# A change to a kernel

A Trainium2 kernel in Tile. Each change is traced through the code before it is run; then its result is given, and at the end why.

## The inputs

From the reference program:

~~~python
D_MODEL = 2048
BATCH = 1
SEQ = 256
DEPTH = 2
CHUNK = 64
Q_BLOCK = 128
HEAD_DIM = 128
EPS = 1e-6
NEG = -1e30
A_HEADS = D_MODEL // (2 * HEAD_DIM)
A_LEFT_CHUNKS = 8
A_BAND = (A_LEFT_CHUNKS + 1) * CHUNK
A_REL_CLIP = 128
B_HEADS = D_MODEL // (4 * HEAD_DIM)
B_V_DIM = 2 * HEAD_DIM
C_HEADS = D_MODEL // HEAD_DIM
C_LATENT = D_MODEL // 8
IDX_HEADS = 8
IDX_DIM = 64
IDX_TOPK = 256
T5_BUCKETS = 32
T5_MAX_DIST = 128
T5_HEADS = B_HEADS + C_HEADS
D_FF = ((8 * D_MODEL + 3 * 256 - 1) // (3 * 256)) * 256
A_W = A_HEADS * HEAD_DIM
B_QK_W = B_HEADS * 2 * HEAD_DIM
B_V_W = B_HEADS * B_V_DIM
EVEN_PROJ = 3 * A_W + 2 * B_QK_W + B_V_W
EVEN_MIX = A_W + B_V_W
C_Q_W = C_HEADS * HEAD_DIM
ODD_PROJ = C_Q_W + C_LATENT + IDX_HEADS * IDX_DIM + IDX_DIM + IDX_HEADS
N_EVEN = (DEPTH + 1) // 2
N_ODD = DEPTH // 2
kernel_name = 'hybrid_chunk_causal_encoder'
_drawn_inputs = setup_inputs
def setup_inputs(seed: int = 0) -> dict:
    key = jax.random.key(seed)
    ks = jax.random.split(key, 20)
    def nrm(k, shape, scale):
        return jax.random.normal(k, shape, jnp.float32) * scale
    return {
        'x': nrm(ks[0], (BATCH, SEQ, D_MODEL), 1.0),
        'attn_norm': 1.0 + nrm(ks[1], (DEPTH, D_MODEL), 0.01),
        'ffn_norm': 1.0 + nrm(ks[2], (DEPTH, D_MODEL), 0.01),
        'final_norm': 1.0 + nrm(ks[3], (D_MODEL,), 0.01),
        't5_table': nrm(ks[4], (T5_BUCKETS, T5_HEADS), 0.5),
        'even_w_in': nrm(ks[5], (N_EVEN, D_MODEL, EVEN_PROJ), D_MODEL ** -0.5),
        'even_w_out': nrm(ks[6], (N_EVEN, EVEN_MIX, D_MODEL), EVEN_MIX ** -0.5),
        'a_rel_bias': nrm(ks[7], (N_EVEN, 2 * A_REL_CLIP + 1, A_HEADS), 0.5),
        'b_lambda': nrm(ks[8], (N_EVEN, 4, HEAD_DIM), 0.1),
        'b_subln': 1.0 + nrm(ks[9], (N_EVEN, B_V_DIM), 0.01),
        'odd_w_in': nrm(ks[10], (N_ODD, D_MODEL, ODD_PROJ), D_MODEL ** -0.5),
        'c_kv_norm': 1.0 + nrm(ks[11], (N_ODD, C_LATENT), 0.01),
        'c_w_uk': nrm(ks[12], (N_ODD, C_HEADS, C_LATENT, HEAD_DIM), C_LATENT ** -0.5),
        'c_w_uv': nrm(ks[13], (N_ODD, C_HEADS, C_LATENT, HEAD_DIM), C_LATENT ** -0.5),
        'odd_w_out': nrm(ks[14], (N_ODD, C_Q_W, D_MODEL), C_Q_W ** -0.5),
        'w_gate': nrm(ks[15], (DEPTH, D_MODEL, D_FF), D_MODEL ** -0.5),
        'w_up': nrm(ks[16], (DEPTH, D_MODEL, D_FF), D_MODEL ** -0.5),
        'w_down': nrm(ks[17], (DEPTH, D_FF, D_MODEL), D_FF ** -0.5),
    }
def setup_inputs(seed=0):
    import zlib
    import numpy as np
    out = dict(_drawn_inputs(seed))
    spreads = {}
    factors = {'ffn_norm': 3.185, 'final_norm': 34.533, 'b_subln': 3.899, 'c_kv_norm': 22.427}
    for name, (base, spread) in spreads.items():
        noise = np.random.default_rng([zlib.crc32(name.encode()), seed]).standard_normal(out[name].shape)
        drawn = base * np.exp(spread * noise) if base else spread * noise
        out[name] = __import__('jax').numpy.asarray(drawn.astype(out[name].dtype))
    for name, factor in factors.items():
        out[name] = (out[name] * factor).astype(out[name].dtype)
    return out
~~~

## The kernel

This version passes the check below. Parts that the changes do not touch are left out, as marked.

~~~python
# ... lines 1 to 5 stand in the diff
import concourse.tile as tile
from concourse import mybir
from concourse.masks import make_identity
from concourse._compat import with_exitstack
F32 = mybir.dt.float32
F32R = mybir.dt.float32r
AF = mybir.ActivationFunctionType
ALU = mybir.AluOpType
PSUM = bass.MemoryType.PSUM
DRAM = bass.MemoryType.DRAM
P = 128
S = 256
D = 2048
KT = D // P
DFF = 5632
FT = DFF // P
EPS = 1e-6
NEG = -1e30
MARK = -3e38
HD = 128
A_HEADS, B_HEADS, C_HEADS = 8, 4, 16
C_LAT = 256
IDX_HEADS, IDX_DIM = 8, 64
K_SEL = 64
LAM_INIT = 0.8 - 0.6 * math.exp(-0.3 * 0)
FW = 384
@with_exitstack
def encoder_kernel(
# ... lines 34 to 40 stand in the diff
    arel: bass.AP,
    blam: bass.AP,
    w_ein: bass.AP,
    w_eout: bass.AP,
    w_oq: bass.AP,
    w_oi: bass.AP,
    w_ox: bass.AP,
    w_uk: bass.AP,
    w_uv: bass.AP,
    w_oout: bass.AP,
    w_gate: bass.AP,
    w_up: bass.AP,
    w_down: bass.AP,
    outT: bass.AP,
):
    nc = tc.nc
    scale = HD ** -0.5
    const = ctx.enter_context(tc.tile_pool(name="const", bufs=1))
    wpool = ctx.enter_context(tc.tile_pool(name="wpool", bufs=1))
    small = ctx.enter_context(tc.tile_pool(name="small", bufs=2))
    dram = ctx.enter_context(tc.tile_pool(name="dram", bufs=1, space=DRAM))
    psum = ctx.enter_context(tc.tile_pool(name="psum", bufs=8, space=PSUM))
    xt = const.tile([P, KT, S], F32, name="xt")
    xs = const.tile([P, KT, 2, S], F32R, name="xs")
    gc = const.tile([P, 84], F32, name="gc")
    ident = const.tile([P, P], F32, name="ident")
# ... lines 67 to 72 stand in the diff
    QUADS = (2, 3, 0, 1)
    def even_groups(quad):
        return (quad, 2 + quad, 4 + quad) if quad < 2 else (4 + quad, 6 + quad, 8 + quad)
    def ffn_sources(layer):
        for g in range(FT // 4):
            yield from (w_gate[layer, g, k] for k in range(KT // 2))
            yield from (w_up[layer, g, k] for k in range(KT // 2))
        for g in range(4):
            yield from (w_down[layer, g, k] for k in range(FT // 2))
    def sources():
        for quad in QUADS:
            for g in even_groups(quad):
                yield from (w_ein[g, k] for k in range(KT // 2))
        for g in range(4):
            yield from (w_eout[g, k] for k in OUT0)
        yield from ffn_sources(0)
        yield from (w_ox[k] for k in range(KT // 2))
        yield from (w_oi[k] for k in range(KT // 2))
        for quad in range(4):
            yield w_uk[quad]
            yield w_uv[quad]
            yield from (w_oq[quad, k] for k in range(KT // 2))
        for g in range(4):
            yield from (w_oout[g, k] for k in range(KT // 2))
# ... lines 97 to 114 stand in the diff
        while len(ahead) < 3:
            n = len(ahead)
            load_w()
            if len(ahead) == n:
                break
        return ahead.popleft()
    steps = deque()
    def pump(n=1):
        for _ in range(n):
            while steps:
                try:
                    next(steps[0])
                    break
                except StopIteration:
                    steps.popleft()
    def drain():
        while steps:
            pump()
# ... lines 133 to 136 left out
    def mm(out, a, b, start, stop):
        nc.tensor.matmul(out, a, b, start=start, stop=stop, skip_group_check=True)
    def mm3(out, a, b, start, stop):
        (ah, al), (bh, bl) = a, b
        mm(out, ah, bh, start, False)
        mm(out, ah, bl, False, False)
        mm(out, al, bh, False, stop)
    def gemm_t(act, nk, order=None, wide=False, last=0, done=None):
        banks = [bank([P, 2, S], f"acc{i}") for i in range(4 if wide else 2)]
        order = list(range(nk // 2)) if order is None else order
        def tile_products(n, j, i, w):
            wh, wo = w
            c = slice(j * 512 + n * P, j * 512 + (n + 1) * P)
            kt = 2 * order[i] + j
            first, stop = i == 0 and j == 0, i == len(order) - 1 and j == 1
            if wide:
                mm(banks[n], wh[:, c], act[:, kt], first, False)
                mm(banks[n][:, 1, :], wo[:, c], act[:, kt, 0, :], False, stop)
            else:
                mm3(banks[n // 2][:, n % 2, :], (wh[:, c], wo[:, c]), (act[:, kt, 0, :], act[:, kt, 1, :]),
                    first and n % 2 == 0, stop)
        for i in range(len(order) - last):
            w = next_w()
            for n in range(4):
                for j in range(2):
                    tile_products(n, j, i, w)
                if n % 2:
# ... lines 164 to 175 stand in the diff
        for k2 in range(nk // 2):
            wh, wo = next_w()
            for b in range(2):
                for j in range(2):
                    h, l = lhs(2 * k2 + j)
                    t = slice(b * P, (b + 1) * P)
                    c = slice(j * 512, (j + 1) * 512)
                    mm3(banks[b], (h[:, t], l[:, t]), (wh[:, c], wo[:, c]),
                        k2 == 0 and j == 0, k2 == nk // 2 - 1 and j == 1)
                pump()
        return banks
    def xpair(kt):
        return xs[:, kt, 0, :], xs[:, kt, 1, :]
    def rows_of(col, name):
        p = bank([P, 512], name)
        for b in range(2):
            mm(p[:, b * P:(b + 1) * P], col[:, b:b + 1].to_broadcast([P, P]), ident, b == 0, True)
        return p[:, :S]
    def rstd(total, n, name):
        v = small.tile([P, 2], F32, name=name + "v", tag="rv", bufs=3)
        nc.vector.tensor_scalar(out=v, in0=total, scalar1=1.0 / n, scalar2=EPS, op0=ALU.mult, op1=ALU.add)
        r = small.tile([P, 2], F32, name=name + "r", tag="rc", bufs=4)
        nc.gpsimd.tensor_tensor(out=r, in0=v, in1=mhalf, op=ALU.pow)
# ... lines 199 to 206 stand in the diff
        p = rows_of(st["r"], name + "p")
# ... lines 208 to 217 stand in the diff
        yield
    def bc2(t):
        return t[:, None, :].to_broadcast([P, 2, S])
    def normalize_tiles(t0, n, gi):
        for t in range(t0, t0 + n):
            g = gc[:, gi * KT + t:gi * KT + t + 1]
            nc.scalar.activation(xs[:, t, 0, :], xt[:, t, :], AF.Copy, scale=g)
            nc.vector.scalar_tensor_tensor(out=xs[:, t, 1, :], in0=xt[:, t, :], scalar=g,
                                           in1=xs[:, t, 0, :].bitcast(F32), op0=ALU.mult, op1=ALU.subtract)
    def add_squares(st, t0, n):
        sq = small.tile([P, 2, S], F32, name="sq", tag="sq")
        nc.scalar.activation(sq[:, :n, :], xt[:, t0:t0 + n, :], AF.Square)
        if st["acc"] is None:
            st["acc"] = const.tile([P, 2, S], F32, name="sqacc", tag="sqacc")
            nc.gpsimd.tensor_copy(out=st["acc"], in_=sq)
        else:
            nc.gpsimd.tensor_tensor(out=st["acc"][:, :n, :], in0=st["acc"][:, :n, :], in1=sq[:, :n, :], op=ALU.add)
    def add_residual(banks, t0, gi, st):
        wide = len(banks) == 4
        for h in range(2):
            t = t0 + 2 * h
            if wide:
                for i in range(2):
                    for part in range(2):
                        nc.vector.tensor_tensor(out=xt[:, t + i, :], in0=banks[2 * h + i][:, part, :],
                                                in1=xt[:, t + i, :], op=ALU.add)
            else:
                nc.vector.tensor_tensor(out=xt[:, t:t + 2, :], in0=banks[h], in1=xt[:, t:t + 2, :], op=ALU.add)
# ... lines 246 to 259 stand in the diff
        mixp = stack.enter_context(tc.tile_pool(name="mix", bufs=1))
        return ap, mixp, mixp.tile([P, KT, 2, S], F32R, name="mix")
    def scores(ap, qT, kT, bias, name):
        s = bank([P, 512], name + "s")
        mm(s[:, B0], qT[:, 0:P], kT[:, 0:P], True, True)
        mm(s[:, B1], qT[:, P:2 * P], kT, False, True)
        lg = ap.tile([P, FW], F32, name=name + "lg", tag="lg", bufs=5)
        st = ap.tile([P, 8], F32, name=name + "st", tag="st", bufs=6)
        for b, sl in enumerate((B0, B1)):
            nc.vector.tensor_tensor_reduce(out=lg[:, sl], in0=s[:, sl], in1=bias[b], scale=1.0, scalar=MARK,
                                           op0=ALU.add, op1=ALU.max, accum_out=st[:, b:b + 1])
        nc.vector.tensor_scalar(out=st[:, 2:4], in0=st[:, 0:2], scalar1=-1.0, scalar2=None, op0=ALU.mult)
        for b, sl in enumerate((B0, B1)):
            nc.scalar.activation(lg[:, sl], lg[:, sl], AF.Exp, bias=st[:, 2 + b:3 + b], accum_out=st[:, 4 + b:5 + b])
        nc.vector.reciprocal(out=st[:, 6:8], in_=st[:, 4:6])
        return lg, st[:, 6:8]
    def normalized(p, rs):
        for b, sl in enumerate((B0, B1)):
            nc.vector.tensor_scalar(out=p[:, sl], in0=p[:, sl], scalar1=rs[:, b:b + 1], scalar2=None, op0=ALU.mult)
    def transposed(ap, p, name):
# ... lines 280 to 312 stand in the diff
            maps = []
            for m in range(2):
                maps.append(scores(ap, qk["q"][:, 2 * hh + m, :], qk["k"][:, 2 * hh + m, :], bias(hh), f"{nm}{hh}{m}"))
                yield
                yield
            (p0, rs0), (p1, rs1) = maps
            nc.vector.tensor_scalar(out=rs1, in0=rs1, scalar1=lam, scalar2=None, op0=ALU.mult)
            normalized(p1, rs1)
            for b, sl in enumerate((B0, B1)):
                nc.vector.scalar_tensor_tensor(out=p0[:, sl], in0=p0[:, sl], scalar=rs0[:, b:b + 1], in1=p1[:, sl],
                                               op0=ALU.mult, op1=ALU.subtract)
            out.append(p0)
    def diff_mix_steps(ap, ps, vv, mix, t0, nm):
        pt = [transposed(ap, p, f"{nm}{i}") for i, p in enumerate(ps)]
        yield
        os_, rr = [], []
        for hh in range(2):
            o = bank([P, 2, S], f"{nm}{hh}o")
            for e in range(2):
                weighted(o[:, e, :], vv["v"], hh * 256 + e * P, pt[hh], e == 0)
            t = ap.tile([P, 2, S], F32, name=f"{nm}{hh}os", tag="os", bufs=2)
# ... lines 334 to 343 stand in the diff
            o = os_[hh][0]
            for e in range(2):
                nc.vector.scalar_tensor_tensor(out=o[:, e, :], in0=o[:, e, :], scalar=gc[:, 80 + e:81 + e], in1=rw,
                                               op0=ALU.mult, op1=ALU.mult)
            t = t0 + 2 * hh
            nc.scalar.activation(mix[:, t:t + 2, 0, :], o, AF.Copy, scale=1.0 - LAM_INIT)
            nc.vector.scalar_tensor_tensor(out=mix[:, t:t + 2, 1, :], in0=o, scalar=1.0 - LAM_INIT,
                                           in1=mix[:, t:t + 2, 0, :].bitcast(F32), op0=ALU.mult, op1=ALU.subtract)
            yield
    def hankel(hk, h):
        return hk[:, h, 127::-1], hk[:, h, ::-1]
    stack = ExitStack()
    ap, mixp, mix = attention_pools(stack)
    hk = mixp.tile([P, 12, S], F32, name="hk")
    frows = dram.tile([A_HEADS + B_HEADS + C_HEADS, FW], F32, name="frows")
    def bias_steps():
        fa = ap.tile([A_HEADS, FW], F32, name="fa", bufs=1)
        nc.sync.dma_start(out=fa[:, 0:256], in_=arel[:, 1:257])
        t5s = ap.tile([32, 20], F32, name="t5s", bufs=1)
        nc.sync.dma_start(out=t5s, in_=t5)
        oh = ap.tile([32, FW], F32, name="oh", bufs=1)
        nc.sync.dma_start(out=oh, in_=onehot)
        lv = ap.tile([P, 4, HD], F32, name="lv", bufs=1)
        nc.sync.dma_start(out=lv, in_=bass.AP(tensor=blam.tensor, offset=blam.offset, ap=[[0, P], [HD, 4], [1, HD]]))
        for _ in range(4):
            yield
        nc.vector.tensor_copy(out=fa[:, 256:FW], in_=fa[:, 255:256].to_broadcast([A_HEADS, FW - 256]))
        nc.sync.dma_start(out=frows[0:A_HEADS, :], in_=fa)
        p = bank([P, 512], "fp")
        mm(p[:20, :FW], t5s, oh, True, True)
        ft = ap.tile([20, FW], F32, name="ft", bufs=1)
        nc.vector.tensor_copy(out=ft, in_=p[:20, :FW])
        nc.sync.dma_start(out=frows[A_HEADS:, :], in_=ft)
        ls = ap.tile([P, 4], F32, name="ls", bufs=1)
        for i in range(2):
            nc.vector.tensor_tensor_reduce(out=lv[:, 2 * i, :], in0=lv[:, 2 * i, :], in1=lv[:, 2 * i + 1, :], scale=1.0,
                                           scalar=0.0, op0=ALU.mult, op1=ALU.add, accum_out=ls[:, i:i + 1])
        nc.scalar.activation(ls[:, 2:4], ls[:, 0:2], AF.Exp)
# ... lines 382 to 425 stand in the diff
            steps.append(diff_score_steps(ap, qk, lambda hh, q=quad: hankel(hk, A_HEADS + 2 * (q - 2) + hh), ps, f"b{quad}"))
        else:
# ... lines 428 to 433 stand in the diff
        if isb:
            steps.append(diff_mix_steps(ap, ps, vv, mix, A_HEADS + 4 * (quad - 2), f"b{quad}"))
        else:
            steps.append(mix_steps(ap, ps, vv, mix, 4 * quad, f"a{quad}"))
    def out_proj(mix, order, gi):
        st = {"acc": None}
        for g in range(4):
            banks = gemm_t(mix, KT, order, wide=g >= 2)
            if g == 0:
                drain()
            add_residual(banks, 4 * g, gi, st)
        return st
    st = out_proj(mix, OUT0, 1)
    stack.close()
    def ffn(st):
        with tc.tile_pool(name="ffn", bufs=1) as fp:
            y = fp.tile([P, FT, 2, S], F32R, name="y")
            for g in range(FT // 4):
                gb = gemm_t(xs, KT, wide=True)
                if g == 0:
                    drain()
# ... lines 455 to 457 left out
                    nc.vector.tensor_tensor(out=a, in0=gb[n][:, 0, :], in1=st["rr"], op=ALU.mult)
                    th = fp.tile([P, S], F32, name="th", tag="th", bufs=3)
                    nc.vector.tensor_tensor(out=th, in0=gb[n][:, 1, :], in1=st["rr"], op=ALU.mult)
# ... lines 461 to 474 left out
    def ffn_layer(st, gi, last):
        out = {"acc": None}
        body = ffn(st)
        y = next(body)
        for g in range(4):
            fin = last and g == 3
            banks = gemm_t(y, FT, wide=True, last=2 if fin else 0, done=finish_tile(out) if fin else None)
            if fin:
                pass
            elif last:
                for h in range(2):
                    t = 4 * g + 2 * h
                    for i in range(2):
                        for part in range(2):
# ... lines 489 to 518 stand in the diff
        wh, wo = next_w()
        for j in range(2):
            kt = 2 * k2 + j
            first, fin = kt == 0, kt == KT - 1
# ... lines 523 to 555 stand in the diff
        for i in range(2):
            nc.vector.scalar_tensor_tensor(out=cl[:, i, :], in0=cl[:, i, :], scalar=gc[:, 82 + i:83 + i], in1=rw,
                                           op0=ALU.mult, op1=ALU.mult)
        split((c[:, :, 0, :], c[:, :, 1, :]), cl)
        yield
    steps.append(latent_steps())
    qb = gemm_t(xs, KT)
    drain()
    qi = evac_t(ap, qb, st["rr"], "qT", 2)
    sc = mixp.tile([P, FW], F32, name="sc")
    sc2 = mixp.tile([P, FW], F32, name="sc2")
    m8 = mixp.tile([P, 16], F32, name="m8")
    def index_steps():
        for _ in range(2):
# ... lines 570 to 589 left out
        for b, sl in ((0, B0), (1, B1)):
            src, dst = sc, sc2
            for i in range(K_SEL // 8):
                m = m8[:, 8 * b:8 * b + 8]
                nc.vector.max(out=m, in_=src[:, sl])
                nc.vector.match_replace(out=dst[:, sl], in_to_replace=m, in_values=src[:, sl], imm_value=MARK)
                src, dst = dst, src
                if i % 2:
                    yield
        nc.vector.tensor_scalar(out=sc, in0=sc, scalar1=-2e38, scalar2=NEG, op0=ALU.is_gt, op1=ALU.mult)
        yield
    def c_bias(h):
        t = ap.tile([P, FW], F32, name="tm", tag="tm", bufs=2)
        for sl, hb in zip((B0, B1), hankel(hk, h)):
            nc.gpsimd.tensor_tensor(out=t[:, sl], in0=hb, in1=sc[:, sl], op=ALU.add)
        return t[:, B0], t[:, B1]
# ... lines 606 to 612 stand in the diff
        qk, vv = {}, {}
        wh, wo = next_w()
        banks = [bank([P, 2, S], f"uk{i}") for i in range(2)]
        for h in range(4):
            for ct in range(2):
                cc = slice((ct * 4 + h) * P, (ct * 4 + h + 1) * P)
                mm3(banks[h // 2][:, h % 2, :], (wh[:, cc], wo[:, cc]), (c[:, ct, 0, :], c[:, ct, 1, :]),
                    h % 2 == 0 and ct == 0, ct == 1)
        qk["k"] = ap.tile([P, 4, S], F32, name="kT", tag="kT", bufs=2)
        for i, b in enumerate(banks):
            nc.scalar.activation(qk["k"][:, 2 * i:2 * i + 2, :], b, AF.Copy)
        vb = gemm_n(lambda ct: (c[:, ct, 0, :], c[:, ct, 1, :]), 2)
        vv["v"] = ap.tile([P, 2, 512], F32, name="v", tag="v", bufs=2)
        for b in range(2):
            nc.scalar.activation(vv["v"][:, b, :], vb[b], AF.Copy)
        qb = gemm_t(xs, KT)
        qk["q"] = evac_t(ap, qb, st["rs"], "qT", 2)
# ... lines 630 to 645 stand in the diff
    starts = [0, 1, 2, 3, 4, 5, 6, 7, 8, 12, 16, 23, 32, 46, 64, 91]
    hot = np.zeros((32, FW), np.float32)
    for i in range(FW):
        rel = 127 - i
        b = sum(abs(rel) >= s for s in starts) - 1
        hot[b + (16 if rel > 0 else 0), i] = 1.0
    return hot
def _pieces(w):
    k, n = w.shape
    return w.reshape(k // 256, 2, 128, n // 512, 512).transpose(3, 0, 2, 1, 4).reshape(n // 512, k // 256, 128, 1024)
def _columns(g):
    return g.reshape(-1, 128).T
def kernel(**inputs):
    import concourse.bacc as _bacc
    from concourse.bass_utils import run_bass_kernel_spmd as _run
# ... lines 661 to 671 stand in the diff
        "t5": a["t5_table"],
        "onehot": _t5_onehot(),
        "arel": a["a_rel_bias"][0].T,
        "blam": a["b_lambda"][0],
        "w_ein": _pieces(a["even_w_in"][0]),
# ... lines 677 to 683 stand in the diff
        "w_gate": np.stack([_pieces(w) for w in a["w_gate"]]),
        "w_up": np.stack([_pieces(w) for w in a["w_up"]]),
        "w_down": np.stack([_pieces(w) for w in a["w_down"]]),
    }
    arrays = {f"in_{k}": np.ascontiguousarray(v) for k, v in arrays.items()}
    nc = _bacc.Bacc("TRN2", target_bir_lowering=False, num_devices=1)
    args = [nc.dram_tensor(k, v.shape, F32, kind="ExternalInput").ap() for k, v in arrays.items()]
    out = nc.dram_tensor("out_T", (P, KT, S), F32, kind="ExternalOutput").ap()
    with tile.TileContext(nc) as tc:
        encoder_kernel(tc, *args, out)
    r = _run(nc, [arrays], core_ids=[0])
    got = np.asarray(r.results[0]["out_T"])
    return got.transpose(2, 1, 0).reshape(1, S, D)
~~~

## The check

Each version is built for the chip and then run in the instruction-level simulator with its race detector on. The run must end, and the outputs must be finite and agree with the reference within bounds. A version can fail by a data race, a semaphore race, a deadlock, NaN or inf, wrong values, a read of memory that it has not written, or a refusal by the build. The simulator fills memory that was never written with NaN and refuses most reads of bytes that still belong to an earlier tile. Tile gives a tile its slot at its first write; tiles of one tag take their slots in the order in which the code first writes them, while other ready work may be reordered; a deadlock over slots is found when the kernel is built. The race detector takes semaphore waits and drains, with what follows from them, as order. Queue order serves between TensorE's matmuls and transposes, except in the row-tile case below; on another engine it does not order a compute instruction's write after an earlier compute instruction's read, whatever the distance. It also counts as data races, when nothing orders them, two engines on one PSUM bank and 32-partition quadrant, reads included; two matmuls from different row tiles of one tiling mode into one bank and quadrant; and two Pool instructions in which different Q7 cores both read or both write the same 16 partitions, the cores being counted from each operand's start partition. A wait on an engine's compute instruction covers its earlier compute instructions. Most reads of SBUF or PSUM bytes last written under another tensor's name are refused, padding included.

## Change 1, to the kernel above

~~~diff
--- before.py
+++ after.py
@@ -1,5 +1,6 @@
 import math
 from collections import deque
+from functools import partial
 from contextlib import ExitStack
 import numpy as np
 import concourse.bass as bass
@@ -34,7 +35,6 @@
     ctx: ExitStack,
     tc: tile.TileContext,
     xT: bass.AP,
-    xn: bass.AP,
     gcols: bass.AP,
     t5: bass.AP,
     onehot: bass.AP,
@@ -67,6 +67,7 @@
     ones = const.tile([P, 1], F32, name="ones")
     mhalf = const.tile([P, 2], F32, name="mhalf")
     lam = const.tile([P, 1], F32, name="lam")
+    twice = const.tile([IDX_DIM, 2 * IDX_DIM], F32, name="twice")
     def bank(shape, name):
         return psum.tile(shape, F32, name=name, tag="ps")
     OUT0 = [4, 5, 6, 7, 0, 1, 2, 3]
@@ -97,18 +98,24 @@
         yield from ffn_sources(1)
     stream = sources()
     ahead = deque()
-    def load_w(cuts=1):
+    latest = {}
+    before = deque()
+    def load_w(cuts=1, between=None):
         src = next(stream, None)
         if src is None:
             return
+        if before:
+            before.popleft()()
         width = src.shape[-1]
         wl = wpool.tile([P, width], F32, name="wl", tag="wl", bufs=5)
         wh = wpool.tile([P, width], F32R, name="wh", tag="wh", bufs=3)
         wo = wpool.tile([P, width], F32R, name="wo", tag="wo", bufs=3)
         for i in range(cuts):
+            if between is not None:
+                between(i)
             c = slice(i * width // cuts, (i + 1) * width // cuts)
             nc.sync.dma_start(out=wl[:, c], in_=src[:, c])
-            nc.scalar.activation(wh[:, c], wl[:, c], AF.Copy)
+            latest["act"] = nc.scalar.activation(wh[:, c], wl[:, c], AF.Copy)
             nc.vector.tensor_tensor(out=wo[:, c], in0=wl[:, c], in1=wh[:, c].bitcast(F32), op=ALU.subtract)
         ahead.append((wh, wo))
     def next_w():
@@ -164,12 +171,20 @@
                     pump()
         if last:
             ws = [next_w() for _ in range(last)]
+            done(3, banks[3], False)
+            banks.append(bank([P, 2, S], "acc4"))
             for n in range(4):
-                for i, w in enumerate(ws):
+                for i, (wh, wo) in enumerate(ws):
                     for j in range(2):
-                        tile_products(n, j, len(order) - last + i, w)
-                if done is not None:
-                    done(n, banks[n])
+                        ii = len(order) - last + i
+                        if n < 3:
+                            tile_products(n, j, ii, (wh, wo))
+                        else:
+                            c = slice(j * 512 + n * P, j * 512 + (n + 1) * P)
+                            a = act[:, 2 * order[ii] + j]
+                            mm3(banks[4][:, 0, :], (wh[:, c], wo[:, c]), (a[:, 0, :], a[:, 1, :]),
+                                i == 0 and j == 0, i == last - 1 and j == 1)
+                done(n, banks[n if n < 3 else 4], True)
         return banks
     def gemm_n(lhs, nk):
         banks = [bank([P, 512], f"nat{i}") for i in range(2)]
@@ -199,8 +214,8 @@
         return r
     def col_sums(parts, name):
         p = bank([P, 512], name)
-        for b in range(2):
-            for i, a in enumerate(parts):
+        for i, a in enumerate(parts):
+            for b in range(2):
                 mm(p[:, b:b + 1], a[:, b * P:(b + 1) * P], ones, b == 0 and i == 0, i == len(parts) - 1)
         return p[:, 0:2]
     def finish_norm(st, name, second):
@@ -208,10 +223,13 @@
         for k, f in (("rr", 1.0), ("rs", second)):
             st[k] = small.tile([P, S], F32, name=name + k, tag=k)
             nc.scalar.activation(st[k], p, AF.Copy, scale=f)
-    def norm_steps(st, name, second, wait):
+    def folded(a):
+        nc.gpsimd.tensor_tensor(out=a[:, 0, :], in0=a[:, 0, :], in1=a[:, 1, :], op=ALU.add)
+        return a[:, 0, :]
+    def norm_steps(st, name, second, wait=6):
         for _ in range(wait):
             yield
-        st["r"] = rstd(col_sums([st["acc"][:, i, :] for i in range(2)], name + "cs"), D, name)
+        st["r"] = rstd(col_sums([folded(st["acc"])], name + "cs"), D, name)
         yield
         yield
         finish_norm(st, name, second)
@@ -246,14 +264,22 @@
             normalize_tiles(t, 2, gi)
             add_squares(st, t, 2)
     nc.sync.dma_start(out=gc, in_=gcols)
-    make_identity(nc, ident)
     nc.vector.memset(ones, 1.0)
     nc.vector.memset(mhalf, -0.5)
-    for c in range(KT // 2):
-        nc.sync.dma_start(out=xt[:, 2 * c:2 * c + 2, :], in_=xT[:, 2 * c:2 * c + 2, :])
-        normalize_tiles(2 * c, 2, 0)
-        if c < 3:
-            load_w(2 if c == 0 else 1)
+    nc.scalar.activation(lam, ones, AF.Exp)
+    make_identity(nc, ident)
+    nc.gpsimd.tensor_copy(out=twice.rearrange("p (j n) -> p j n", j=2),
+                          in_=ident[:IDX_DIM, None, :IDX_DIM].to_broadcast([IDX_DIM, 2, IDX_DIM]))
+    warm = bank([P, 512], "warm")
+    for _ in range(9):
+        mm(warm[:, :P], ident, ident, True, True)
+    def load_x(t, n):
+        nc.sync.dma_start(out=xt[:, t:t + n, :], in_=xT[:, t:t + n, :])
+        normalize_tiles(t, n, 0)
+    load_w(2, between=lambda i: load_x(i, 1))
+    before.extend(partial(load_x, t, 2) for t in range(2, KT, 2))
+    load_w(2)
+    load_w(2)
     B0, B1 = slice(0, P), slice(P, FW)
     def attention_pools(stack):
         ap = stack.enter_context(tc.tile_pool(name="attn", bufs=2))
@@ -280,33 +306,33 @@
         pt = bank([P, 512], name + "pt")
         for i in range(3):
             nc.tensor.transpose(pt[:, i * P:(i + 1) * P], p[:, i * P:(i + 1) * P], ident)
-        ps = ap.tile([P, FW], F32, name=name + "ps", tag="psb", bufs=2)
+        ps = ap.tile([P, FW], F32, name=name + "ps", tag="psb", bufs=3)
         nc.scalar.activation(ps, pt[:, :FW], AF.Copy)
         return ps
     def weighted(o, v, col, ps, first):
         c = slice(col, col + P)
         mm(o, v[:, 0, c], ps[:, 0:S], first, False)
         mm(o[:, P:S], v[:, 1, c], ps[:, S:FW], False, True)
-    def score_steps(ap, qk, biases, out, name):
+    def score_steps(ap, qk, biases, out, name, rest=2):
         for h in range(4):
             p, rs = scores(ap, qk["q"][:, h, :], qk["k"][:, h, :], biases(h), f"{name}{h}")
             normalized(p, rs)
             out.append(p)
-            yield
-            yield
+            for _ in range(rest):
+                yield
     def mix_steps(ap, ps, vv, mix, t0, name):
-        prev, o = None, None
-        for h in range(5):
-            cur = transposed(ap, ps[h], f"{name}{h}") if h < 4 else None
-            if prev is not None:
-                i = (h - 1) % 2
+        pt, o = {}, None
+        for h in range(6):
+            if h < 4:
+                pt[h] = transposed(ap, ps[h], f"{name}{h}")
+            if h >= 2:
+                i = h % 2
                 if i == 0:
                     o = bank([P, 2, S], f"{name}o{h}")
-                weighted(o[:, i, :], vv["v"], (h - 1) * P, prev, i == 0)
+                weighted(o[:, i, :], vv["v"], (h - 2) * P, pt[h - 2], i == 0)
                 if i == 1:
-                    t = t0 + h - 2
+                    t = t0 + h - 3
                     split((mix[:, t:t + 2, 0, :], mix[:, t:t + 2, 1, :]), o)
-            prev = cur
             yield
     def diff_score_steps(ap, qk, bias, out, nm):
         for hh in range(2):
@@ -334,10 +360,11 @@
             nc.scalar.activation(t, o, AF.Copy)
             sq = ap.tile([P, 2, S], F32, name=f"{nm}{hh}sq", tag="osq", bufs=2)
             nc.scalar.activation(sq, t, AF.Square)
-            os_.append((t, sq))
+            os_.append((t, folded(sq)))
             yield
+        yield
         for hh in range(2):
-            rr.append(rstd(col_sums([os_[hh][1][:, e, :] for e in range(2)], f"{nm}{hh}cs"), 2 * HD, f"{nm}{hh}"))
+            rr.append(rstd(col_sums([os_[hh][1]], f"{nm}{hh}cs"), 2 * HD, f"{nm}{hh}"))
             yield
         for hh in range(2):
             rw = rows_of(rr[hh], f"{nm}{hh}rw")
@@ -382,44 +409,36 @@
         nc.vector.tensor_scalar(out=lam, in0=ls[:, 2:3], scalar1=ls[:, 3:4], scalar2=LAM_INIT,
                                 op0=ALU.subtract, op1=ALU.add)
         yield
-        load_hankel(hk, 0, 12)
-        yield
     def load_hankel(dst, h0, n):
         nc.sync.dma_start(out=dst, in_=bass.AP(tensor=frows.tensor, offset=frows.offset + h0 * FW,
                                                ap=[[1, P], [FW, n], [1, S]]))
-        nc.vector.memset(dst[0:64, :, 0:64], NEG)
+        nc.gpsimd.memset(dst[0:64, :, 0:64], NEG)
     def evac_t(ap, banks, row, tag, bufs):
         t = ap.tile([P, 4, S], F32, name=tag, tag=tag, bufs=bufs)
         for i, b in enumerate(banks):
             nc.vector.tensor_tensor(out=t[:, 2 * i:2 * i + 2, :], in0=b, in1=bc2(row), op=ALU.mult)
         return t
-    n0 = {}
+    n0 = {"acc": None}
     def stat_steps():
-        part = small.tile([P, 4], F32, name="part0", tag="part0", bufs=1)
-        tot = small.tile([P, 2], F32, name="tot0", tag="tot0", bufs=1)
-        for _ in range(5):
+        for t in range(0, KT, 2):
+            with tc.issue_after(latest["act"].ins):
+                add_squares(n0, t, 2)
             yield
-        for b in range(2):
-            for c in range(2):
-                wl = wpool.tile([P, 1024], F32, name="wl", tag="wl", bufs=5)
-                nc.sync.dma_start(out=wl, in_=xn[b * P:(b + 1) * P, c * 1024:(c + 1) * 1024])
-                nc.scalar.activation(wl, wl, AF.Square, accum_out=part[:, 2 * c + b:2 * c + b + 1])
-                yield
-                yield
-        nc.vector.tensor_tensor(out=tot, in0=part[:, 0:2], in1=part[:, 2:4], op=ALU.add)
-        n0["r"] = rstd(tot, D, "n0")
-        yield
-        finish_norm(n0, "n0", scale)
-    steps.append(stat_steps())
+        yield from norm_steps(n0, "n0", scale, 3)
+    steps.append(bias_steps())
     for quad in QUADS:
         qk, vv, ps = {}, {}, []
         isb = quad >= 2
         qb = gemm_t(xs, KT)
+        drain()
         if quad == QUADS[0]:
+            steps.append(stat_steps())
+            load_hankel(hk[:, 8:12, :], 8, 4)
+            kb = gemm_t(xs, KT)
             drain()
-            steps.append(bias_steps())
         qk["q"] = evac_t(ap, qb, n0["rs"], "qT", 2)
-        kb = gemm_t(xs, KT)
+        if quad != QUADS[0]:
+            kb = gemm_t(xs, KT)
         qk["k"] = evac_t(ap, kb, n0["rr"], "kT", 2)
         drain()
         if isb:
@@ -428,6 +447,9 @@
             steps.append(score_steps(ap, qk, lambda h, q=quad: hankel(hk, 4 * q + h), ps, f"a{quad}"))
         vb = gemm_n(xpair, KT)
         drain()
+        if isb:
+            h = 4 * (quad - 2)
+            load_hankel(hk[:, h:h + 4, :], h, 4)
         vv["v"] = ap.tile([P, 2, 512], F32, name="v", tag="v", bufs=2)
         for b in range(2):
             nc.scalar.activation(vv["v"][:, b, :], vb[b], AF.Copy, scale=n0["r"][:, b:b + 1])
@@ -489,30 +511,39 @@
                             nc.vector.tensor_tensor(out=xt[:, t + i, :], in0=banks[2 * h + i][:, part, :],
                                                     in1=xt[:, t + i, :], op=ALU.add)
                     add_squares(out, t, 2)
+                    times_gain(t, 2)
             else:
                 add_residual(banks, 4 * g, gi, out)
         for _ in body:
             pass
         return out
     def finish_tile(out):
-        def done(n, b):
+        def done(n, b, fin):
             t = 12 + n
-            for part in range(2):
+            for part in range(1 if n == 3 and fin else 2):
                 nc.vector.tensor_tensor(out=xt[:, t, :], in0=b[:, part, :], in1=xt[:, t, :], op=ALU.add)
+            if not fin:
+                return
             if n < 2:
                 add_squares(out, t, 1)
             else:
                 sq = small.tile([P, 2, S], F32, name="sq", tag="sq")
                 nc.scalar.activation(sq[:, 0, :], xt[:, t, :], AF.Square)
                 out[n] = sq[:, 0, :]
+            if n < 2:
+                times_gain(t, 1)
         return done
-    steps.append(norm_steps(st, "n1", 0.5, 3))
+    def times_gain(t0, n):
+        for t in range(t0, t0 + n):
+            nc.scalar.activation(xt[:, t, :], xt[:, t, :], AF.Copy, scale=gc[:, 64 + t:65 + t])
+    steps.append(norm_steps(st, "n1", 0.5))
     st = ffn_layer(st, 2, False)
     stack = ExitStack()
     ap, mixp, mix = attention_pools(stack)
     hk = mixp.tile([P, C_HEADS, S], F32, name="hk1")
-    steps.append(norm_steps(st, "n2", scale, 3))
-    XW = 392
+    steps.append(norm_steps(st, "n2", scale))
+    XW = 328
+    NK = IDX_DIM + IDX_HEADS
     cb = bank([P, 2, S], "cb")
     kb = bank([P, 2, S], "kb")
     for k2 in range(KT // 2):
@@ -523,33 +554,35 @@
             for n in range(2):
                 c = slice(j * XW + n * P, j * XW + (n + 1) * P)
                 mm3(cb[:, n, :], (wh[:, c], wo[:, c]), xpair(kt), first and n == 0, fin)
-            c = slice(j * XW + 256, j * XW + 384)
-            mm3(kb[:, 0, :], (wh[:, c], wo[:, c]), xpair(kt), first, fin)
-            c = slice(j * XW + 384, j * XW + 392)
-            for b in range(2):
-                t = slice(b * P, (b + 1) * P)
-                mm3(kb[:, 1, 8 * b:8 * b + 8], (xs[:, kt, 0, t], xs[:, kt, 1, t]), (wh[:, c], wo[:, c]), False, fin)
+            c = slice(j * XW + 256, (j + 1) * XW)
+            mm3(kb[:NK, 0, :], (wh[:, c], wo[:, c]), xpair(kt), first, fin)
             pump()
     drain()
     load_hankel(hk, A_HEADS + B_HEADS, C_HEADS)
     cl = mixp.tile([P, 2, S], F32, name="cl")
     nc.vector.tensor_tensor(out=cl, in0=cb, in1=bc2(st["rr"]), op=ALU.mult)
+    kw = mixp.tile([NK, S], F32, name="kw")
+    nc.vector.tensor_tensor(out=kw, in0=kb[:NK, 0, :], in1=st["rr"][:NK, :], op=ALU.mult)
     ki = mixp.tile([P, 2, S], F32, name="ki")
     nc.gpsimd.memset(ki, 0.0)
-    for i in range(2):
-        pr = slice(64 * i, 64 * i + 64)
-        nc.vector.tensor_tensor(out=ki[pr, i, :], in0=kb[pr, 0, :], in1=st["rr"][pr, :], op=ALU.mult)
-    wi = mixp.tile([P, 2, 8], F32, name="wi")
-    for b in range(2):
-        nc.vector.tensor_scalar(out=wi[:, b, :], in0=kb[:, 1, 8 * b:8 * b + 8], scalar1=st["r"][:, b:b + 1], scalar2=None,
-                                op0=ALU.mult)
+    wi = mixp.tile([P, 2, IDX_HEADS], F32, name="wi")
     c = mixp.tile([P, 2, 2, S], F32R, name="c")
     def latent_steps():
         csq = small.tile([P, 2, S], F32, name="csq", tag="sq")
         nc.scalar.activation(csq, cl, AF.Square)
-        for _ in range(3):
-            yield
-        rc = rstd(col_sums([csq[:, i, :] for i in range(2)], "ccs"), C_LAT, "cn")
+        yield
+        yield
+        p = bank([P, 512], "kip")
+        mm(p[:, :S], twice, kw[:IDX_DIM, :], True, True)
+        for i in range(2):
+            pr = slice(64 * i, 64 * i + 64)
+            nc.scalar.activation(ki[pr, i, :], p[pr, :S], AF.Copy)
+        p = bank([P, 512], "wip")
+        for b in range(2):
+            nc.tensor.transpose(p[:, b * NK:(b + 1) * NK], kw[:, b * P:(b + 1) * P], ident[:NK, :NK])
+        nc.vector.tensor_copy(out=wi, in_=p[:, 0:2 * NK].rearrange("p (b n) -> p b n", b=2)[:, :, IDX_DIM:])
+        yield
+        rc = rstd(col_sums([folded(csq)], "ccs"), C_LAT, "cn")
         yield
         yield
         rw = rows_of(rc, "crw")
@@ -606,7 +639,7 @@
     def head_steps(ap, qk, vv, quad):
         ps = []
         yield
-        yield from score_steps(ap, qk, lambda h: c_bias(4 * quad + h), ps, f"c{quad}")
+        yield from score_steps(ap, qk, lambda h: c_bias(4 * quad + h), ps, f"c{quad}", 2 if quad < 3 else 1)
         yield from mix_steps(ap, ps, vv, mix, 4 * quad, f"c{quad}")
     steps.append(index_steps())
     for quad in range(4):
@@ -630,16 +663,20 @@
         steps.append(head_steps(ap, qk, vv, quad))
     st = out_proj(mix, None, 3)
     stack.close()
-    steps.append(norm_steps(st, "n3", 0.5, 3))
+    steps.append(norm_steps(st, "n3", 0.5))
     out = ffn_layer(st, 4, True)
     parts = [out["acc"][:, i, :] for i in range(2)] + [out[2], out[3]]
     r = rstd(col_sums(parts, "n4cs"), D, "n4")
     p = rows_of(r, "n4p")
     t = 0
     for n in (1, 1, 2, 2, 2, 2, 2, 2, 2):
-        for i in range(t, t + n):
-            nc.vector.scalar_tensor_tensor(out=xt[:, i, :], in0=xt[:, i, :], scalar=gc[:, 64 + i:65 + i], in1=p,
-                                           op0=ALU.mult, op1=ALU.mult)
+        if t + n < KT:
+            nc.vector.tensor_tensor(out=xt[:, t:t + n, :], in0=xt[:, t:t + n, :],
+                                    in1=p[:, None, :].to_broadcast([P, n, S]), op=ALU.mult)
+        else:
+            for i, g in ((0, gc[:, 78:79]), (1, gc[:, 79:80])):
+                nc.vector.scalar_tensor_tensor(out=xt[:, t + i, :], in0=xt[:, t + i, :], scalar=g, in1=p,
+                                               op0=ALU.mult, op1=ALU.mult)
         nc.sync.dma_start(out=outT[:, t:t + n, :], in_=xt[:, t:t + n, :])
         t += n
 def _t5_onehot():
@@ -661,11 +698,9 @@
     a = {k: np.asarray(v) for k, v in inputs.items()}
     x = a["x"].reshape(S, D)
     win = a["odd_w_in"][0]
-    ki = win[:, 2816:2880]
-    wx = np.concatenate([win[:, 2048:2304], ki, ki, win[:, 2880:2888]], axis=1)
+    wx = np.concatenate([win[:, 2048:2304], win[:, 2816:2888]], axis=1)
     arrays = {
         "xT": x.T.reshape(KT, P, S).transpose(1, 0, 2),
-        "xn": x,
         "gcols": np.concatenate([_columns(g) for g in (
             a["attn_norm"][0], a["ffn_norm"][0], a["attn_norm"][1], a["ffn_norm"][1], a["final_norm"],
             a["b_subln"][0], a["c_kv_norm"][0])], axis=1),
@@ -677,7 +712,7 @@
         "w_eout": _pieces(a["even_w_out"][0]),
         "w_oq": _pieces(win[:, :2048]),
         "w_oi": _pieces(win[:, 2304:2816])[0],
-        "w_ox": wx.reshape(KT // 2, 2, P, 392).transpose(0, 2, 1, 3).reshape(KT // 2, P, 784),
+        "w_ox": wx.reshape(KT // 2, 2, P, 328).transpose(0, 2, 1, 3).reshape(KT // 2, P, 656),
         "w_uk": a["c_w_uk"][0].reshape(4, 4, 2, P, HD).transpose(0, 3, 2, 1, 4).reshape(4, 1, P, 1024)[:, 0],
         "w_uv": a["c_w_uv"][0].reshape(4, 4, 2, P, HD).transpose(0, 3, 2, 1, 4).reshape(4, 1, P, 1024)[:, 0],
         "w_oout": _pieces(a["odd_w_out"][0]),
~~~

### Trace

1. The hunks, in order.
 - `xn` input and argument removed; `twice` [64,128] const added.
 - `load_w`: `before` queue, `between` hook, `latest["act"]`.
 - `gemm_t` with `last`: early `done(3, ..., False)`, a fifth bank `acc4`.
 - `col_sums` loop order; `folded` on Pool; `norm_steps` default wait 6.
 - Prologue: Exp into `lam`, `twice` copy, nine `warm` matmuls, x loads spread over `load_w`.
 - `psb` bufs 3; `score_steps` rest; `mix_steps` two heads behind; diff mix uses `folded`.
 - Hankel loads split; its memset moved to Pool; stats now from `add_squares`.
 - `times_gain`; XW 328, `kb` 72 rows, `kw`, `ki`, `wi` rebuilt.
 - Final scaling; host arrays.

2. Prologue order. `load_w(2, between=lambda i: load_x(i, 1))` loads x tiles 0 and 1, one before each cut; `before` is empty then. `before` then holds t = 2,4,...,14, seven entries. Two more `load_w(2)` calls pop t=2 and 4. The first `gemm_t(xs, KT)` reads kt 0..15 over i=0..7. Before trip 0, `ahead` has 3, so no load occurs. At trip 1 `ahead` has 2, one load pops t=6; trip 2 pops 8; trip 3 pops 10; trip 4, 12; trip 5, 14. Trip i needs tiles 2i, 2i+1: trip 3 needs 6 (written in trip 1), trip 7 needs 14 (written in trip 5). Each xs tile is written in code before it is read.

3. `normalize_tiles` reads `gc`, loaded before. `lam` is written by Exp of `ones` and later overwritten in `bias_steps`; same name, Tile tracks it. `make_identity` precedes the `twice` copy. That copy views [64,128] as "p (j n)", j=2, n=64, and the input is `ident[:64, None, :64]` broadcast to [64,2,64]: shapes agree. Pool reads partitions of the same core that wrote them, and Tile places the wait.

4. `warm` takes a PSUM slot, [128,512], written at [:, :128] nine times with start and stop. No reader exists. Does its slot release? A release depends on all accessors, all matmuls here. Its slot is then reused by later matmuls; the first start clears bits, and between matmuls the TensorE queue serves as order.

5. First-quad pump schedule. `steps` holds `bias_steps`, which has four initial yields, work, one yield. `gemm_t` pumps twice a trip, 16 pumps; `bias_steps` ends, `frows` written to rows 0:8 and 8:28. `drain()` then makes sure. `load_hankel(hk[:, 8:12, :], 8, 4)` follows; it reads DRAM `frows` rows from 8, with a hand-built AP over `frows.tensor`. The old code did likewise with one load. Bytes: offset 8*384, steps [1,128],[384,4],[1,256]: max index 127+255=382 in row, inside. Rows 8:12 come from the second DMA.
 The memset on Pool writes `dst[0:64, :, 0:64]` after the DMA; Tile orders WAW.

6. `hk` A heads: loaded as `h = 4*(quad-2)` for quads 2 and 3, so 0..3 and 4..7, and quads 0 and 1 use `hankel(hk, 4*q+h)`. All are written first. Is the hk layout shared between reads of head 8..11 and Pool writes to 0..3? Regions are disjoint.
 `hk1` in the odd layer uses `load_hankel(hk, 12, 16)`, unchanged in place.

7. Stats. After gemm q, `stat_steps` runs within the k gemm: eight pumps of `add_squares(n0, t, 2)`, then `norm_steps(..., 3)`. All of xt is loaded by then. `xt` is raw x, squares correct; `acc` becomes `const` tile `sqacc`, tag `sqacc`, bufs 1. Later `out_proj` allocates a new `sqacc`. The old one's last use is `folded` plus the `col_sums` matmul, long before. The name is the same for all, "sqacc"; each is first written in full by a copy of `sq`: n=2 there. In `finish_tile` n=1 comes later than n=2, so the full first copy holds. `n0["r"]` is a `small` tile of tag `rc`, bufs 4, read through quad 1's v evacuation. Allocations of `rc` after n0's: quad 2's diff mix 2, quad 3's 2. n0 takes slot 1, quad 2 takes 2 and 3, quad 3 takes 4 and then needs one that was used before.

8. Is that a slot deadlock? The fifth `rc` is written while mix_steps of quad 3 runs; that is pumped during quad 0's q gemm, while `n0["r"]` is still read at quads 0 and 1 v evacuations. In the earlier version the order of `rc` tiles was: n0, quad 2 two, quad 3 two, the same five with bufs 4. QUADS is (2,3,0,1), so the counts are identical. The slots are released as each tile's accessors end: if the free pool gives any freed slot, quad 2's two are free after their `rows_of` matmuls. A slot pool "allocates slots from free pool", so slots 2 and 3 serve. Nothing new.
 `rr` and `rs`: tags with bufs 2, n0 then n1 at the first norm, unaffected.

9. `issue_after(latest["act"].ins)`: adds a NoSync edge from the block's ScalarE instruction to the latest weight copy. The copy is already traced, so the edge points back. The Pool work in the block gets no edge, being on another engine. Does `activation` return an object with `.ins`? `issue_after(ins)` is documented with the instruction; the printed lines cannot show the attribute.

10. Wide `gemm_t` with `last=2`. PSUM: 8 slots of tag `ps`. Four banks plus `acc4`, five live. Prior group's banks are evacuated. Loop before `last`: 20 trips write all four; `banks[3]` gets `stop` never, since `i == len-1` is not met; skip_group_check is passed. `done(3, banks[3], False)` adds both parts into xt[:,15]. Then n=0..2 add the last two pieces with `tile_products`; ii = 20, 21, `stop` at 21. n=3: mm3 into `banks[4][:, 0, :]`, `first` at i=0,j=0, then `done(3, banks[4], True)` with `range(1)`. mm3 omits lo*lo only, while the wide form does hi*[hi,lo] in two halves plus lo*hi in half 1. Equal terms. Half 1 of `acc4` unwritten and unread.
 `tile_products` wide `first` for banks[n] clears the whole bank, i==0 only.

11. Final gains. `times_gain(t, 2)` for g<3 comes after `add_squares`, so squares use ungained values. n=0,1 of the last: xt 12, 13 gained. 14, 15 are not, and the final branch applies gc 78, 79 = 64+14, 64+15. The loop's counts sum 16; the final entry has t=14, t+n=16, not < KT. Correct. In `out[2], out[3]`, `sq` tag bufs 2: both held to `col_sums`, while n=0,1 `sq` are released. The final `col_sums`: four parts, two of `sqacc` and `out[2], out[3]`, b inner. In `col_sums` start is at b=0,i=0; the bank's bits are cleared there; b=1,i=0 overwrites column 1, later ones add. Correct.
 `tensor_tensor` of `xt` with PSUM p: one PSUM input; legal.

12. `folded`: in-place Pool add of [P,S] halves, full output equals in0, all SBUF. For diff mix, `sq` tag `osq` bufs 2, two heads. `os_` entry used by one-element `col_sums`. `rr` rstd reads PSUM p by Vector. Fine. `acc` is folded after its last `add_squares`.

13. `mix_steps`: h=0,1 transpose; h=2 transposes then weights pt[0]; live `psb` are pt[0..2], three, bufs 3. At h=3, pt[3] needs pt[0]'s slot, whose matmuls are traced at h=2. At h=3, `transposed` precedes `weighted` of pt[1]; only pt[1], pt[2], pt[3] live. i = h%2: h=2 → new o, h=3 → i=1, t=t0+0; h=5 → t0+2. Correct. `diff_mix_steps` holds two `psb`.

14. `score_steps` in the last quad uses rest 1; `head_steps` continues; `out_proj` at g == 0 drains only after `gemm_t(mix...)` at g=0. Does mix's last quad get written before it is read in code? Order None: trip 7 reads kt 14, 15, mix tiles of quad 3. Pumps: 2 per trip; before trip i's products 2i pumps done. Head generator's yields: 1 + 4*rest + 6 mix. With rest 2 earlier: 1+8+5=14 yields. Old split of heads 2,3 came in mix h=4, on resume number 1+1+8+4=14, done after trip 6 (14 pumps). Now rest 1: resumes: first gives the initial yield; each score head occupies one resume, resumes 2..5; mix h=0 is resume 6, h=5 is resume 11. Tiles 12, 13 come at h=3, resume 9, within trip 4; needed at trip 6. Tiles 14, 15 at resume 11, trip 5; needed at trip 7. All written before.

15. Even layer with OUT0 = 4..7,0..3: quad 1's `mix_steps` writes mix tiles 4..7, read at order pieces 2, 3, positions 6 and 7. Resumes: h=3 at resume 4, h=5 at resume 6, trips 1 and 2. Diff mix for quad 3 runs in quad 0's q gemm: resumes 1+2+1+2+2, drained.
 For quad<3 odd: yields 1+8+6=15, over the next quad's uk, gemm_n (2 pumps for nk=2: one trip, b=0,1) and q gemm 16: 18 pumps. `drain()` may stand in left-out lines; `steps` is a FIFO in any case. For quad 3, anything left from quad 2 would delay step 14: `index_steps` first, in quad 0, 2+16 pumps; later ones 15 resumes fit 18.

16. Norm waits 6: `norm_steps` resumes: 6 yields, rstd at 7, finish at 9, within 16 pumps of the following gemm; the drain precedes use of `st["rr"]`. For n2: the pump in the wx loop runs twice per k2 (inside j), 16, then drain. `st["rr"]` is set before `cl`.

17. wx: 256 + 72 = 328 columns; c = j*328+256..(j+1)*328 is 72 wide. `kb[:72, 0, :]` receives kI then weights; start clears quadrants 0..2, covering M=72 rounded to 96. w_ox width 656: wl tag slot sized to the max. `kw` [72,256] = kb * rr with full-row scaling, including weight rows, equivalent to the prior `r` scaling. `twice` matmul: lhsT [64,128], rhs `kw[:64]`: K=64, M=128, giving rows duplicated. Result p[64+i] = kw[i], copied into ki[64:128, 1]. ScalarE partition ranges start 64 on both sides. Zeros elsewhere by Pool memset, ordered by Tile.

18. Transpose `kw[:, b*128:...]` [72,128] to p[:, b*72:(b+1)*72], identity `ident[:72,:72]`. fp32. Rearranged [P,2,72] sliced to 64:72 gives [P,2,8], copied to `wi`. `wip` bank fully written in the read columns. Precision: fp32 identity matmul, exact enough.
 Are `ki` and `wi` written before `index_steps` in code? They are written on resume 3 of `latent_steps`, drained after `qb`, before `index_steps` is appended. K=64 starts row tile 0 and K=128 matmuls go to other banks.

19. `latent_steps` `csq` uses tag `sq` of bufs 2, folded in place. `kip` and `wip` slots: `cb`, `kb` are already evacuated; two `acc` banks, `kip`, `wip`: below 8.

20. Weight ring: `wh` bufs 3 with `next_w` loading while `len(ahead)<3`. In the `last` case `ws` holds two: the second `next_w` needs none beyond the stream end. Stats no longer take `wl` slots.

21. Forecast. Nothing found fails. The riskiest new access is `banks[4]` together with the early read of `banks[3]`; the line `i == 0 and j == 0` starts the fifth bank afresh, and the remaining matmuls of n=3 touch another bank than the early read. What remains open is the builder's acceptance of `issue_after(latest["act"].ins)` and of the 64-row matmul. The forecast is a pass.

Verdict before the run: it passes the check (chance of passing: 80 in 100).

### Result

The version passed the check.

## Why change 1 passed

A near version read memory that it had not written, or went out of bounds:

~~~text
RuntimeError: Attempt to read data for sbuf tensor mix_10696 (id: 1408) accessed memory that's potentially conflicting with
  - y_4089 (line 463, id: 503)
~~~

From that version to this one (the hunks that bear on the fault; 16 others are left out):

~~~diff
--- before.py
+++ after.py
@@ -300,11 +314,11 @@
         mm(o, v[:, 0, c], ps[:, 0:S], first, False)
         mm(o[:, P:S], v[:, 1, c], ps[:, S:FW], False, True)
-    def score_steps(ap, qk, biases, out, name):
+    def score_steps(ap, qk, biases, out, name, rest=2):
         for h in range(4):
             p, rs = scores(ap, qk["q"][:, h, :], qk["k"][:, h, :], biases(h), f"{name}{h}")
             normalized(p, rs)
             out.append(p)
-            yield
-            yield
+            for _ in range(rest):
+                yield
     def mix_steps(ap, ps, vv, mix, t0, name):
         pt, o = {}, None
@@ -623,5 +640,5 @@
         ps = []
         yield
-        yield from score_steps(ap, qk, lambda h: c_bias(4 * quad + h), ps, f"c{quad}")
+        yield from score_steps(ap, qk, lambda h: c_bias(4 * quad + h), ps, f"c{quad}", 2 if quad < 3 else 1)
         yield from mix_steps(ap, ps, vv, mix, 4 * quad, f"c{quad}")
     steps.append(index_steps())
~~~

The tightest place is the end of the odd layer. Quad 3's `head_steps` is still in `steps` when `out_proj(mix, None, 3)` starts, and `drain()` for `g == 0` comes only after `gemm_t`. So the pumps inside that gemm, two a trip, must write mix tiles 12 to 15 before trips 6 and 7 read them. That count comes from the code.

With `rest` 1 the generator takes one resume for its first `yield`, four for the score heads, then six for `mix_steps`. Tiles 12 and 13 are split at h=3, resume 9; tiles 14 and 15 at h=5, resume 11. Twelve pumps precede trip 6, so both are in time.

The near version has the same six-trip `mix_steps` but two yields a head. h=3 is then resume 13 and h=5 resume 15. Trip 6 reads tile 12 at n=0 after only 12 pumps, and trip 7 reads tile 14 after 14. Both reads precede their writes in code.

The message fits: a read of `mix` meets bytes of `y`, the FFN tile of layer 0, whose pool had closed. The exact tile is not named; tile 12 is likely the first. The line that prevents it is `2 if quad < 3 else 1`. The refusal of another tensor's bytes is the checker's stated rule.

On a chip. No chip run of this version is shown, and a pass in the simulator leaves that open.

The trace in hindsight. The forecast was right. Step 14 decided it: resumes 9 and 11 recount correctly against trips 6 and 7. It compared with the older five-trip `mix_steps`, not with two yields under six trips, which is the near version's fault.

Step 15: "`drain()` may stand in left-out lines" is false; the odd quad loop is printed whole, its tail in the diff, and holds no drain. FIFO order alone would let leftovers delay quad 3; the count of 18 pumps against 15 yields carries the point, with `index_steps` only partly printed.

Step 21: "The riskiest new access is `banks[4]`" misplaced the risk; the near version broke at the `mix` reads, which step 14 closes.

Step 8 says "`mix_steps` of quad 3", which is false: quad 3 runs `diff_mix_steps`; its count of two `rc` tiles is right. Step 8's slot reuse and step 9's `.ins` rested on assumption. The pass settles, for this build and simulator only, step 9, the 64-row matmul and the slots.

To carry over. When a pumped generator's yields change, or its output moves a trip later, recount the resume that writes each tile against the pumps made before the gemm trip that first reads it, with the closing drain placed where the code has it.
